# A change to a kernel

A Trainium2 kernel in Tile for eight cores. Each change is traced through the code before it is run; then its result is given, and at the end why.

## The inputs

From the reference program:

~~~python
D_MODEL = 2048
BATCH = 1
SEQ = 256
DEPTH = 1
N_Q_HEADS = 16
N_KV_HEADS = 2
HEAD_DIM = 64
Q_PER_KV = N_Q_HEADS // N_KV_HEADS
WINDOW = 128
BLOCK = 128
ATTN_WIDTH = N_Q_HEADS * HEAD_DIM
KV_WIDTH = N_KV_HEADS * HEAD_DIM
SSM_GROUP = 16
SSM_GROUPS = 32
SSM_WIDTH = SSM_GROUP * SSM_GROUPS
SSM_STATE = 64
DT_MIN = 0.001
DT_MAX = 0.1
D_FF = 5632
CONV_WIDTH = 3
RMS_EPS = 1e-6
IN_COLS = ATTN_WIDTH + 2 * KV_WIDTH + SSM_WIDTH + 2 * D_MODEL
SPLIT_POINTS = (ATTN_WIDTH, ATTN_WIDTH + KV_WIDTH, ATTN_WIDTH + 2 * KV_WIDTH,
                ATTN_WIDTH + 2 * KV_WIDTH + SSM_WIDTH,
                ATTN_WIDTH + 2 * KV_WIDTH + SSM_WIDTH + D_MODEL)
NEG_BIG = -1e30
kernel_name = "hybrid_swa_s5_convffn_block"
~~~

The reference program's inputs, by name, type and shape, before any split over the cores:

~~~text
x: bfloat16 [1, 256, 2048]
attn_norm_g: bfloat16 [1, 2048]
w_in: bfloat16 [1, 2048, 5888]
b_in: bfloat16 [1, 5888]
attn_sinks: bfloat16 [1, 16]
ssm_a_re: bfloat16 [1, 32, 64]
ssm_a_im: bfloat16 [1, 32, 64]
ssm_log_dt: bfloat16 [1, 32]
ssm_b_re: bfloat16 [1, 32, 64, 16]
ssm_b_im: bfloat16 [1, 32, 64, 16]
ssm_c_re: bfloat16 [1, 32, 16, 64]
ssm_c_im: bfloat16 [1, 32, 16, 64]
ssm_d: bfloat16 [1, 512]
w_glu: bfloat16 [1, 512, 1024]
b_glu: bfloat16 [1, 1024]
w_branch_attn: bfloat16 [1, 1024, 2048]
w_branch_ssm: bfloat16 [1, 512, 2048]
w_out: bfloat16 [1, 2048, 2048]
ffn_norm_g: bfloat16 [1, 2048]
w_up: bfloat16 [1, 2048, 11264]
conv_w: bfloat16 [1, 3, 5632]
conv_b: bfloat16 [1, 5632]
w_down: bfloat16 [1, 5632, 2048]
final_norm_g: bfloat16 [2048]
~~~

## The kernel

This version passes the check below. Parts that the changes do not touch are left out, as marked.

~~~python
import ml_dtypes
import numpy as np
from concourse import bass, mybir
from concourse.kernels.custom_comms.operand import DstId, remote_transfer
from concourse.libnrt import PhysicalAddress, get_dma_mask_from_physical, logical_to_physical_core_id
BF = mybir.dt.bfloat16
F32 = mybir.dt.float32
F16 = mybir.dt.float16
ACTF = mybir.ActivationFunctionType
OP = mybir.AluOpType
AX = mybir.AxisListType
POOL = mybir.EngineType.Pool
SHARD = ("core_a", "core_b", "hbm")
PI = float(np.pi)
MAGIC = 12582912.0
UP_TILES = (("g", 0), ("g", 128), ("g", 256), ("t", 384), ("g", 448), ("g", 576))
CH_Q, CH_K, CH_V, CH_U, CH_GA, CH_GS = 0, 1024, 1152, 1280, 1792, 3840
def input_shard_spec():
    return {
        "w_branch_attn": (None, None, SHARD),
        "w_branch_ssm": (None, None, SHARD),
        "w_out": (None, None, SHARD),
# ... lines 23 to 26 left out
        "final_norm_g": (SHARD,),
        "attn_sinks": (None, SHARD),
        "ssm_a_re": (None, SHARD, None),
        "ssm_a_im": (None, SHARD, None),
# ... lines 31 to 34 left out
        "ssm_c_im": (None, SHARD, None, None),
        "ssm_d": (None, SHARD),
    }
def exchange_plan(node_id_4):
    phys = [logical_to_physical_core_id(l, node_id_4, trn_type="TRN2") for l in range(128)]
    out = {}
    for lg, ps in enumerate(phys):
        base, me = lg - lg % 8, lg % 8
        taken, dsts = 0, []
# ... lines 44 to 55 left out
def kernel(tc, ins, outs):
    nc = tc.nc
    plans = [exchange_plan(0), exchange_plan(1)]
    x, out = ins["x"][0], outs[0][0]
    w_in, b_in = ins["w_in"][0], ins["b_in"]
    q_i, s_i = np.arange(128)[:, None], np.arange(256)[None, :]
    dist = q_i + 128 - s_i
# ... lines 63 to 70 left out
    hi = ((bits + 0x7FFF + ((bits >> 16) & 1)) & 0xFFFF0000).astype(np.uint32).view(np.float32)
    slopes_np = np.concatenate([hi, slopes - hi], axis=1) * np.ones((1, 1, 128), np.float32)
    ebt_np = np.concatenate([np.eye(128), np.arange(256)[None, :] * np.ones((128, 1))], axis=1).astype(ml_dtypes.bfloat16)
    ebt_d = nc.inline_tensor(np.ascontiguousarray(ebt_np), name="ebt_tab")
    misc_d = nc.inline_tensor(misc_np, name="misc_tab")
    slopes_d = nc.inline_tensor(np.ascontiguousarray(slopes_np).astype(ml_dtypes.bfloat16), name="slopes_tab")
    vec, act, gp, pe, sp = nc.vector, nc.scalar, nc.gpsimd, nc.tensor, nc.sync
    with tc.sbuf_pool(name="sb", bufs=1) as sb, tc.sbuf_pool(name="wk", bufs=2) as wk, \
            tc.psum_pool(name="ps", bufs=7) as ps, tc.psum_pool(name="pacc", bufs=1) as pacc:
        def S(shape, dt, name, tag=None):
            return sb.tile(shape, dt, name=name, tag=tag or name)
        def W(shape, dt, name, bufs=None):
            return wk.tile(shape, dt, name=name, tag=name, **({"bufs": bufs} if bufs else {}))
        def P(shape, dt=F32, name="mm"):
            return ps.tile(shape, dt, name=name, tag="mm")
        arA = S([128, 6144], BF, "arA")
        arB = S([128, 4096], BF, "arB")
        arC = S([128, 2, 8, 129], F32, "arC")
        arCb = arC[:].rearrange("p b r t -> p (b r t)").bitcast(BF)
        attn_all = arCb[:, 0:2048].rearrange("p (b r t) -> p b r t", b=2, r=8)
        y_all = arCb[:, 2048:3072].rearrange("p (b j t) -> p b j t", b=2, j=4)
        x3_all, x3_bf = arC, arCb.rearrange("p (b r t) -> p b r t", b=2, r=8)
        mg_all = S([128, 2, 8, 256], BF, "mg_all")
        x2_all = S([128, 2, 8, 129], F32, "x2_all")
# ... lines 95 to 97 left out
        wba = arA[:, 4096:6144].rearrange("p (j n) -> p j n", j=8)
        wgs = arB[:].rearrange("p (j n) -> p j n", j=16)
        recv = [arB, arC, mg_all, x2_all]
        with tc.collective(replica_groups=[list(range(8))], shared_outs=[t[:] for t in recv], sems=16) as cc, \
                tc.manual_schedule():
# ... lines 103 to 122 left out
            def gather(move, acquire):
                sem = sems.pop(0)
                for arm in tc.SwitchCoreId([POOL], n=256):
                    me, _, (ph, mask), total = plans[arm.node_id_4 & 1][arm.pa.phys]
                    pa = PhysicalAddress.from_phys(ph)
                    dst, src = move(me)
                    srcs.append(src)
                    cc.remote_dma_fused([remote_transfer(dst_ids=[DstId(rid=pa.rid, pnc=pa.pnc)], dma_engine_mask=mask,
                                                         remote_sem=sem.sem, src=src, dst=dst)], local_sem=done)
                    assert bin(mask).count("1") == 8
                    if me == 0:
                        cc.wait_inc(sem, total, acquire=acquire)
                sent.append(8)
# ... lines 136 to 141 left out
            zt = S([128, 512], BF, "zt")
            vr1 = S([10, 128], BF, "vr1")
            vr2 = S([14, 128], BF, "vr2")
            vr3 = S([24, 128], BF, "vr3")
            bglu = S([128, 1024], BF, "bglu")
            vec.memset(scr[:], 0.0)
            vec.memset(zt[:], 0.0)
            vec.memset(vr1[:], 0.0)
            vec.memset(vr2[:], 0.0)
            vec.memset(bglu[:], 0.0)
# ... lines 152 to 164 left out
            eye2 = S([128, 128], BF, "eye2")
            ones = S([128, 128], F32, "ones")
            row1 = S([128, 128], BF, "row1")
            onesb = S([128, 1], BF, "onesb")
            sp.dma_start(out=ebt[:], in_=ebt_d[:, :])
            with nc.allow_non_contiguous_dma(reason="small parameter vectors"):
                sp.dma_start(out=vr0[4:6, :].rearrange("s (g p) -> s g p", g=2),
                              in_=ins["ssm_log_dt"][:, :].rearrange("o (s g) -> (o s) g", g=2).unsqueeze(2).to_broadcast([2, 2, 64]))
                sp.dma_start(out=vr0[0:2, :], in_=ins["ssm_a_re"][0].rearrange("(s g) p -> s (g p)", s=2))
                sp.dma_start(out=vr0[2:4, :], in_=ins["ssm_a_im"][0].rearrange("(s g) p -> s (g p)", s=2))
                for b in range(2):
                    act.dma_start(out=xt[b][:], in_=x[b * 128:(b + 1) * 128, :])
                gp.dma_start(out=vrg[:], in_=ins["attn_norm_g"][:, :].rearrange("o (a n) -> (o a) n", n=128))
                gp.dma_start(out=misc[:], in_=misc_d[:, :])
                gp.dma_start(out=br[:], in_=ins["ssm_b_re"][0].rearrange("(s g) p h -> (g p) s h", s=2))
                gp.dma_start(out=bi[:], in_=ins["ssm_b_im"][0].rearrange("(s g) p h -> (g p) s h", s=2))
            gp.dma_start(out=cr[:], in_=ins["ssm_c_re"][0].rearrange("g h p -> (g h) p"))
            gp.dma_start(out=ci[:], in_=ins["ssm_c_im"][0].rearrange("g h p -> (g h) p"))
            pid = sp.partition_id()
            grp = (pid // 4) * 64
            w_in_k = w_in.rearrange("(j p) n -> p j n", p=128)
            wu64 = S([128, 16, 64], BF, "wu64")
            wkv = S([128, 16, 128], BF, "wkv")
            wq = S([128, 16, 128], BF, "wq")
            wo = S([128, 16, 256], BF, "wo")
            sp.dma_start(out=wu64[:], in_=w_in_k[:, :, bass.ds(pid * 64 + CH_U, 64)])
            sp.dma_start(out=vr1[2:3, 0:64], in_=b_in[:, bass.ds(pid * 64 + CH_U, 64)])
            sp.dma_start(out=vr1[1:2, 0:64], in_=b_in[:, bass.ds(grp + CH_K, 64)])
            sp.dma_start(out=wkv[:, :, 0:64], in_=w_in_k[:, :, bass.ds(grp + CH_K, 64)])
            sp.dma_start(out=vr1[1:2, 64:128], in_=b_in[:, bass.ds(grp + CH_V, 64)])
            sp.dma_start(out=vr1[0:1, :], in_=b_in[:, bass.ds(pid * 128, 128)])
            sp.dma_start(out=vr1[5:9, :], in_=slopes_d[bass.ds(pid, 1), :, :].rearrange("o p n -> (o p) n"))
            sp.dma_start(out=wkv[:, :, 64:128], in_=w_in_k[:, :, bass.ds(grp + CH_V, 64)])
            sp.dma_start(out=wq[:], in_=w_in_k[:, :, bass.ds(pid * 128, 128)])
            chain, marks = [], {}
            mk = S([128, 16], F32, "mk")
            def mark(name):
                marks[name] = gp.memset(mk[:, len(marks):len(marks) + 1], 0.0)
            def after(later, earlier, why):
                tc.add_manual_dep(later.ins, earlier.ins.name,
                                  mybir.DependencyInfo(mybir.DependencyClass.Sync, mybir.DependencyReason.DATA), reason=why)
            def wload(o, i, hold=None, depth=2):
                ld = sp.dma_start(out=o, in_=i)
                if len(chain) >= depth:
                    after(ld, chain[-depth], "limit the loads in flight")
                if hold:
                    after(ld, marks[hold], "let the exchange go first")
                chain.append(ld)
            HALVES = (slice(0, 8), slice(8, 16))
            wglu = S([128, 4, 1024], BF, "wglu")
            w_glu_k = ins["w_glu"][0].rearrange("(j p) n -> p j n", p=128)
            wbs = S([128, 4, 256], BF, "wbs")
            xo = S([128, 2, 256], BF, "xo")
            wo_k = ins["w_out"][0].rearrange("(j p) n -> p j n", p=128)
            wM = S([128, 16, 768], BF, "wM")
            wD = S([128, 16, 256], BF, "wD")
            w_up_k = ins["w_up"][0].rearrange("(j p) n -> p j n", p=128)
            for hs in HALVES:
                wload(wga[:, hs, :], w_in_k[:, hs, bass.ds(pid * 256 + CH_GA, 256)])
            sp.dma_start(out=vr2[10:12, :], in_=b_in[:, bass.ds(pid * 256 + CH_GA, 256)].rearrange("o (a n) -> (o a) n", n=128))
            sp.dma_start(out=vr2[12:14, :], in_=b_in[:, bass.ds(pid * 256 + CH_GS, 256)].rearrange("o (a n) -> (o a) n", n=128))
            sp.dma_start(out=vr2[0:2, :], in_=ins["ffn_norm_g"][:, :].rearrange("o (a n) -> (o a) n", n=128))
            sp.dma_start(out=bglu[0:1, :], in_=ins["b_glu"][:, :])
            cb = ins["conv_b"][:, :]
            sp.dma_start(out=vr3[0:3, :], in_=cb[:, 0:384].rearrange("o (a n) -> (o a) n", n=128))
            sp.dma_start(out=vr3[3:4, 64:128], in_=cb[:, 384:448])
            sp.dma_start(out=vr3[4:6, :], in_=cb[:, 448:704].rearrange("o (a n) -> (o a) n", n=128))
            for h in range(2):
                wload(wglu[:, 2 * h:2 * h + 2, :], w_glu_k[:, 2 * h:2 * h + 2, :])
            for t, (kind, f0) in enumerate(UP_TILES):
                lo = 64 if kind == "t" else 0
                sp.dma_start(out=vr3[6 + 3 * t:9 + 3 * t, lo:128], in_=ins["conv_w"][0, :, f0:f0 + 128 - lo])
            def load_branches():
                for i_, hs in enumerate(HALVES):
                    wload(wgs[:, hs, :], w_in_k[:, hs, bass.ds(pid * 256 + CH_GS, 256)], hold=None if i_ else "y0")
                wload(wba, ins["w_branch_attn"][0].rearrange("(j p) n -> p j n", p=128))
                wload(wbs[:], ins["w_branch_ssm"][0].rearrange("(j p) n -> p j n", p=128))
                wload(xo[:], x.rearrange("(b p) n -> p b n", p=128)[:, :, bass.ds(pid * 256, 256)])
                for hs in HALVES:
                    wload(wo[:, hs, :], wo_k[:, hs, :])
            gfin = S([128, 256], BF, "gfin")
            def load_up():
                for i_ in range(4):
                    hs = slice(4 * i_, 4 * i_ + 4)
                    wload(wM[:, hs, 0:448], w_up_k[:, hs, bass.ds(pid * 704, 448)], hold=None if i_ else "mg0")
                for i_ in range(4):
                    hs = slice(4 * i_, 4 * i_ + 4)
                    wload(wgA[:, hs, :], w_up_k[:, hs, bass.ds(pid * 704 + 5632, 384)])
                for hs in HALVES:
                    wload(wM[:, hs, 448:768], w_up_k[:, hs, bass.ds(pid * 704 + 5632 + 384, 320)])
                for hs in HALVES:
                    wload(wD[:, hs, :], w_up_k[:, hs, bass.ds(pid * 704 + 448, 256)])
                sp.dma_start(out=gfin[:], in_=ins["final_norm_g"][:].unsqueeze(0).to_broadcast([128, 256]))
            def load_down():
                for h in range(2):
                    for t, (kind, f0) in enumerate(UP_TILES):
                        n = 64 if kind == "t" else 128
                        cs = slice(h * 1024, h * 1024 + 1024)
                        wload(wd[t][0:n, cs], ins["w_down"][0, f0:f0 + n, cs], depth=4)
            act.activation(scr[:], scr[:], ACTF.Exp)
            act.dma_start(out=vr1[9:10, 0:64], in_=ins["ssm_d"][:, :])
            with nc.allow_non_contiguous_dma(reason="sinks"):
                act.dma_start(out=vr1[3:5, :], in_=ins["attn_sinks"][:, :].rearrange("o h -> h o").to_broadcast([2, 128]))
            def warm(n):
                wp = P([128, 512])
                for _ in range(n):
                    pe.matmul(wp[:], lhsT=zt[:, 0:128], rhs=zt[:], start=True, stop=True)
            warm(11)
            eyeh = S([128, 128], F16, "eyeh")
            vec.tensor_copy(eyeh[:], eyeb)
            gp.memset(row1[:], 0.0)
            gp.memset(row1[0:1, :], 1.0)
            gp.memset(ones[:], 1.0)
            gp.memset(onesb[:], 1.0)
            xT = S([128, 16, 256], F16, "xT")
            sqj = [W([128, 2048], F16, "xn") for _ in range(2)]
            ss = [S([128, 2], F32, f"ss{b}") for b in range(2)]
            rs = [S([128, 1], F32, f"rs{b}") for b in range(2)]
            dgx = [S([128, 128], F16, f"dgx{b}") for b in range(2)]
            def sumsq(b, dve):
                act.activation(sqj[b][:, 0:2048 - dve], xt[b][:, 0:2048 - dve], ACTF.Square, accum_out=ss[b][:, 0:1])
                if dve:
                    vec.tensor_tensor_reduce(out=sqj[b][:, 2048 - dve:], in0=xt[b][:, 2048 - dve:], in1=xt[b][:, 2048 - dve:],
                                             scale=1.0, scalar=0.0, op0=OP.mult, op1=OP.add, accum_out=ss[b][:, 1:2])
            def rstd(b):
                tot = ss[b][:, 0:1]
                if b == 0:
                    tot = rs[b][:]
                    vec.tensor_tensor(tot, ss[b][:, 0:1], ss[b][:, 1:2], OP.add)
                vec.tensor_scalar(rs[b][:], tot, 1.0 / 2048, 1e-6, OP.mult, OP.add)
                gp.tensor_tensor(rs[b][:], rs[b][:], nhalf[:], OP.pow)
            def dgx_(b):
                vec.tensor_scalar(dgx[b][:], eyeh[:], rs[b][:, 0:1], None, OP.mult)
            sumsq(0, 1024)
            rstd(0)
            v0_ps = P([128, 6], BF)
            pe.transpose(v0_ps[:], vr0[:], eyeb[0:6, 0:6])
            vt0 = S([128, 6], F32, "vt0")
            vec.tensor_copy(vt0[:], v0_ps[:])
# ... lines 304 to 312 left out
            SC = 2 * PI * 0.9999995
# ... lines 314 to 323 left out
            dgx_(0)
            vec.reciprocal(den, den)
            gp.tensor_tensor(rar, arf, den, OP.mult)
            gp.tensor_tensor(rai, aif, den, OP.mult)
            for s in range(2):
                vec.tensor_scalar(ak[:, s, :], tv, fr[:, s:s + 1], MAGIC, OP.mult, OP.add)
            gp.tensor_tensor(c1, sh, sh, OP.mult)
            gp.tensor_scalar(c1, c1, -2.0, 1.0, OP.mult, OP.add)
            vg_ps = P([128, 16], BF)
            pe.transpose(vg_ps[:], vrg[:], eyeb[0:16, 0:16])
            vtg = S([128, 16], F32, "vtg")
            vec.tensor_copy(vtg[:], vg_ps[:])
            warm(3)
            gp.tensor_tensor(ni, rm, sn, OP.mult)
            gp.tensor_tensor(nr, rm, c1, OP.mult)
            gp.tensor_scalar(nr, nr, -1.0, None, OP.add)
            gp.tensor_tensor(zre, nr, rar, OP.mult)
            gp.tensor_tensor(zim, ni, rar, OP.mult)
            gp.tensor_tensor(t0, ni, rai, OP.mult)
            gp.tensor_tensor(kk, nr, rai, OP.mult)
            gp.tensor_tensor(zre, zre, t0, OP.add)
            gp.tensor_tensor(zim, zim, kk, OP.subtract)
            def xtrans(b, groups, on_act):
                tsl = slice(b * 128, b * 128 + 128)
                for g in groups:
                    pt = P([128, 4, 128])
                    for j in range(4):
                        jj = 4 * g + j
                        pe.matmul(pt[:, j, :], lhsT=xt[b][:, jj * 128:jj * 128 + 128], rhs=dgx[b][:], start=True, stop=True)
                    if g in on_act:
                        for j in range(4):
                            act.activation(xT[:, 4 * g + j, tsl], pt[:, j, :], ACTF.Copy, scale=vtg[:, 4 * g + j:4 * g + j + 1])
                    else:
                        vec.tensor_tensor(xT[:, 4 * g:4 * g + 4, tsl], pt[:], vtg[:, 4 * g:4 * g + 4].unsqueeze(2).to_broadcast([128, 4, 128]), OP.mult)
            vt1_ps = P([128, 10], BF)
            vt1 = S([128, 10], F32, "vt1")
            xtrans(0, range(4), (1,))
            sumsq(1, 0)
            vec.tensor_scalar(ak, ak, -MAGIC, None, OP.add)
            for s in range(2):
                vec.scalar_tensor_tensor(ang[:, s, :], tv, fr[:, s:s + 1], ak[:, s, :], OP.mult, OP.subtract)
            warm(4)
            pe.transpose(vt1_ps[:], vr1[:], eyeb[0:10, 0:10])
            vec.tensor_copy(vt1[:], vt1_ps[:])
            act.activation(sinT, ang, ACTF.Sin, scale=SC)
            zb = [z.unsqueeze(2).to_broadcast([128, 2, 16]) for z in (zre, zim)]
            bt = S([128, 4, 2, 16], F32, "bt")
            bb = [S([128, 2, 4, 16], BF, f"bb{i}") for i in range(2)]
            gp.tensor_tensor(bt[:, 0], br[:], zb[0], OP.mult)
            gp.tensor_tensor(bt[:, 1], bi[:], zb[1], OP.mult)
            gp.tensor_tensor(bt[:, 2], bi[:], zb[0], OP.mult)
            gp.tensor_tensor(bt[:, 3], br[:], zb[1], OP.mult)
            gp.tensor_tensor(bt[:, 0], bt[:, 0], bt[:, 1], OP.subtract)
            gp.tensor_tensor(bt[:, 2], bt[:, 2], bt[:, 3], OP.add)
            rstd(1)
            for i in range(2):
                vec.tensor_tensor(bb[i][:], bt[:, 2 * i].unsqueeze(2).to_broadcast([128, 2, 4, 16]),
                                  bmask.unsqueeze(3).to_broadcast([128, 2, 4, 16]), OP.mult)
            dgx_(1)
            cz = [S([64, 4, 64], BF, f"cz{i}") for i in range(2)]
            for t, c in zip(cz, (cr, ci)):
                gp.tensor_tensor(t[:], c[:].unsqueeze(1).to_broadcast([64, 4, 64]), cmask.unsqueeze(2).to_broadcast([64, 4, 64]), OP.mult)
            snkf = vt1[:, 3:5]
            nsnk = S([128, 2], F32, "nsnk")
            vec.tensor_scalar(nsnk[:], snkf, -1.0, None, OP.mult)
            slp = S([128, 2], F32, "slp")
            vec.tensor_tensor(slp[:], vt1[:, 5:7], vt1[:, 7:9], OP.add)
            ddiag = S([64, 64], BF, "ddiag")
            vec.tensor_scalar(ddiag[:], eye[0:64, 0:64], vt1[0:64, 9:10], None, OP.mult)
            for h in range(2):
                gp.tensor_scalar(mb[:, h, :], negd, slp[:, h:h + 1], None, OP.mult)
            uT = S([64, 256], BF, "uT")
            kk2T = S([128, 256], F16, "kk2T")
            vT = S([128, 256], BF, "vT")
            qT = S([128, 256], F16, "qT")
            bu_ps = {}
            def proj(w, m, dst, tsl):
                for j in range(16):
                    pe.matmul(dst, lhsT=w[:, j, m], rhs=xT[:, j, tsl], start=(j == 0), stop=(j == 15))
            def u_proj(b):
                tsl = slice(b * 128, b * 128 + 128)
                u_ps = P([64, 128])
                proj(wu64, slice(0, 64), u_ps[:], tsl)
                act.activation(uT[:, tsl], u_ps[:], ACTF.Identity, bias=vt1[0:64, 2:3])
            def kv(b):
                tsl = slice(b * 128, b * 128 + 128)
                kv_ps = P([128, 128])
                proj(wkv, slice(0, 128), kv_ps[:], tsl)
                act.activation(kk2T[0:64, tsl], kv_ps[0:64, :], ACTF.Identity, bias=vt1[0:64, 1:2])
                act.activation(kk2T[64:128, tsl], kv_ps[0:64, :], ACTF.Identity, bias=vt1[0:64, 1:2])
                act.activation(vT[64:128, tsl], kv_ps[64:128, :], ACTF.Identity, bias=vt1[64:128, 1:2])
            def q(b):
                tsl = slice(b * 128, b * 128 + 128)
                q_ps = P([128, 128])
                proj(wq, slice(0, 128), q_ps[:], tsl)
                act.activation(qT[:, tsl], q_ps[:], ACTF.Identity, bias=vt1[:, 0:1])
            def bu_mm(b):
                tsl = slice(b * 128, b * 128 + 128)
                bu_ps[b] = pacc.tile([128, 2, 2, 128], F32, name="bu_ps", tag="acc")
                for i in range(2):
                    for s in range(2):
                        pe.matmul(bu_ps[b][:, i, s, :], lhsT=bw[:, i, s, :], rhs=uT[:, tsl], start=True, stop=True)
            bw = S([64, 2, 2, 128], BF, "bw")
            cw = S([128, 3, 2, 64], BF, "cw")
            bt_ps = P([64, 2, 2, 128], BF)
            ct_ps = P([128, 2, 2, 64], BF)
            u_proj(0)
            act.activation(ak, ang, ACTF.Abs)
            act.activation(cosT, ak, ACTF.Sin, scale=-SC, bias=hpi[:])
            act.activation(scr[:], scr[:], ACTF.Gelu)
            warm(4)
            for i in range(2):
                for s in range(2):
                    pe.transpose(bt_ps[:, i, s, :], bb[i][:, s].rearrange("p g h -> p (g h)"), eyeb)
            vec.tensor_copy(bw[:], bt_ps[:])
            bu_mm(0)
            for i in range(2):
                for s in range(2):
                    pe.transpose(ct_ps[:, i, s, :], cz[i][:, 2 * s:2 * s + 2, :].rearrange("p a n -> p (a n)"), eyeb[0:64, 0:64])
            xtrans(1, (0, 1), (0, 1))
            kv(0)
            q(0)
            xc = {}
            def tri(ap):
                return ap.unsqueeze(1).to_broadcast([128, 2, 2, 128])
            def four(ap):
                return ap.rearrange("p (i s t) -> p i s t", i=2, s=2)
            def scan_mults(b):
                tsl = slice(b * 128, b * 128 + 128)
                Pm, Qm = four(scan[:, b]), four(scan[:, 2 + b])
                vec.tensor_tensor(Qm, bu_ps[b][:], tri(sinT[:, :, tsl]), OP.mult)
                vec.tensor_tensor(Pm, bu_ps[b][:], tri(cosT[:, :, tsl]), OP.mult)
                vec.tensor_tensor(Pm[:, 0], Pm[:, 0], Qm[:, 1], OP.add)
                gp.tensor_tensor(Pm[:, 1], Pm[:, 1], Qm[:, 0], OP.subtract)
            def scan_run(b):
                Pm, wst, prev = four(scan[:, b]), four(scan[:, 4 + b]), four(scan[:, 4])
                for i in range(2):
                    for s in range(2):
                        init = 0.0 if b == 0 else prev[:, i, s, 127:128]
                        vec.tensor_tensor_scan(wst[:, i, s, :], rm[:, s:s + 1].to_broadcast([128, 128]), Pm[:, i, s, :], init, OP.mult, OP.add)
            def scan_turn(b):
                tsl = slice(b * 128, b * 128 + 128)
                wst = four(scan[:, 4 + b])
                xc[b] = [S([128, 2, 2, 128], BF, f"xc{b}{n}") for n in range(2)]
                vec.tensor_tensor(xc[b][0][:], wst, tri(cosT[:, :, tsl]), OP.mult)
                vec.tensor_tensor(xc[b][1][:], wst, tri(sinT[:, :, tsl]), OP.mult)
            gy = [S([64, 128], BF, f"gy{b}") for b in range(2)]
            y_ps = {}
            def y_out(b):
                tsl = slice(b * 128, b * 128 + 128)
                yp = P([64, 128])
                pe.matmul(yp[:], lhsT=ddiag[:], rhs=uT[:, tsl], start=True, stop=False)
                for s in range(2):
                    for n, (c_, t_, i_) in enumerate(((0, 0, 0), (2, 0, 1), (1, 1, 1), (2, 1, 0))):
                        pe.matmul(yp[:], lhsT=cw[:, c_, s, :], rhs=xc[b][t_][:, i_, s, :], start=False, stop=(s == 1 and n == 3))
                act.activation(gy[b][:], yp[:], ACTF.Gelu)
                send(lambda me, r, b=b: (y_all[(me % 2) * 64:(me % 2) * 64 + 64, b, me // 2, :], gy[b][:]), [y_all[:, b]])
                mark(f"y{b}")
# ... lines 482 to 490 left out
            def attn_scores(b):
                n_s = 128 * (b + 1)
                off = 256 - n_s
                sc = W([128, 2, 256], F32, "sc")
                ng = W([128, 2], F32, "ng")
                s_ps = [P([128, 256]) for _ in range(2)]
                for h in range(2):
                    hs = slice(h * 64, h * 64 + 64)
                    pe.matmul(s_ps[h][:, 0:n_s], lhsT=qT[hs, b * 128:(b + 1) * 128], rhs=kk2T[hs, 0:n_s], start=True, stop=True)
                for h in range(2):
                    vec.tensor_tensor_reduce(out=sc[:, h, 0:n_s], in0=s_ps[h][:, 0:n_s], in1=mb[:, h, off:256], scale=-0.125,
                                             scalar=nsnk[:, h:h + 1], op0=OP.add, op1=OP.min, accum_out=ng[:, h:h + 1])
                st[b] = (sc, ng, n_s)
            def attn_exp(b):
                sc, ng, n_s = st[b]
                rsum = W([128, 2], F32, "rsum")
                es = W([128, 2], F32, "es")
                pb = W([128, 2, 256], BF, "pb")
                for h in range(2):
                    act.activation(pb[:, h, 0:n_s], sc[:, h, 0:n_s], ACTF.Exp, bias=ng[:, h:h + 1], scale=-1.0, accum_out=rsum[:, h:h + 1])
                for h in range(2):
                    act.activation(es[:, h:h + 1], ng[:, h:h + 1], ACTF.Exp, bias=snkf[:, h:h + 1])
                st[b] = (pb, rsum, es)
            def attn_norm(b):
                pb, rsum, es = st[b]
                vec.tensor_tensor(rsum[:], rsum[:], es[:], OP.add)
                vec.reciprocal(rsum[:], rsum[:])
                dgr = W([128, 2, 128], F16, "dgr")
                for h in range(2):
                    vec.tensor_scalar(dgr[:, h, :], eyeh[:], rsum[:, h:h + 1], None, OP.mult)
                st[b] = (pb, dgr)
            def v_tok(b):
                v_ps = P([128, 64], BF)
                pe.transpose(v_ps[:], vT[64:128, b * 128:(b + 1) * 128], eyeb[64:128, 64:128])
                vec.tensor_copy(v_sb[:, b, :], v_ps[:])
            def attn_pt(b):
                pb, dgr = st[b]
                pT_ps = P([128, 4, 128])
                for h in range(2):
                    for sbk in range(b + 1):
                        pe.matmul(pT_ps[:, h * (b + 1) + sbk, :], lhsT=pb[:, h, sbk * 128:(sbk + 1) * 128], rhs=dgr[:, h, :], start=True, stop=True)
                pT = W([128, 4, 128], BF, "pT")
                act.activation(pT[:, 0:2 * (b + 1), :], pT_ps[:, 0:2 * (b + 1), :], ACTF.Copy)
                st[b] = pT
            def attn_pv(b):
                pT = st[b]
                o_ps = P([128, 128])
                for h in range(2):
                    for sbk in range(b + 1):
                        pe.matmul(o_ps[h * 64:(h + 1) * 64, :], lhsT=v_sb[:, sbk, :], rhs=pT[:, h * (b + 1) + sbk, :], start=(sbk == 0), stop=(sbk == b))
                act.activation(attnT[b][:], o_ps[:], ACTF.Copy)
                send(lambda me, r, b=b: (attn_all[:, b, me, :], attnT[b][:]), [attn_all[:, b]])
                mark(f"attn{b}")
            gth = {n: S([128, 2, 256], F32, f"gth_{n}") for n in "as"}
            gate_ps = {}
            def gate_mm(nm, b, m):
                if m == 0:
                    gate_ps[nm, b] = P([128, 2, 128])
                proj(wga if nm == "a" else wgs, slice(m * 128, m * 128 + 128), gate_ps[nm, b][:, m, :], slice(b * 128, b * 128 + 128))
            def gate_act(nm, b):
                row = 0 if nm == "a" else 2
                tsl = slice(b * 128, b * 128 + 128)
                for m in range(2):
                    act.activation(gth[nm][:, m, tsl], gate_ps[nm, b][:, m, :], ACTF.Tanh, bias=vth[:, row + m:row + m + 1], scale=0.5)
                if nm == "s":
                    gp.tensor_scalar(gth[nm][:, :, tsl], gth[nm][:, :, tsl], 0.5, 0.5, OP.mult, OP.add)
            def gate(nm, b):
                gate_mm(nm, b, 0)
                gate_mm(nm, b, 1)
                gate_act(nm, b)
# ... lines 561 to 566 left out
            def glu(b):
                gps, vps = P([128, 4, 128]), P([128, 4, 128])
                for dst, c0 in ((gps, 512), (vps, 0)):
                    for m in range(4):
                        c = slice(c0 + m * 128, c0 + m * 128 + 128)
                        pe.matmul(dst[:, m, :], lhsT=bglu[:, c], rhs=row1[:], start=True, stop=False)
                        for j in range(4):
                            pe.matmul(dst[:, m, :], lhsT=wglu[:, j, c], rhs=y_all[:, b, j, :], start=False, stop=(j == 3))
                gg = wk.tile([128, 4, 128], F32, name="gg", tag="sc", bufs=2)
                act.activation(gg[:], gps[:], ACTF.Tanh, scale=0.5)
                vec.scalar_tensor_tensor(ssm2[:, b], gg[:], 1.0, vps[:], OP.add, OP.mult)
            mg = [S([128, 2, 128], BF, f"mg{b}") for b in range(2)]
            def branch_attn(b):
                a_ps = P([128, 2, 128])
                for m in range(2):
                    for j in range(8):
                        pe.matmul(a_ps[:, m, :], lhsT=wba[:, j, m * 128:m * 128 + 128], rhs=attn_all[:, b, j, :], start=(j == 0), stop=(j == 7))
                m1 = W([128, 2, 128], F32, "m1")
                vec.scalar_tensor_tensor(m1[:], gth["a"][:, :, b * 128:b * 128 + 128], 1.0, a_ps[:], OP.add, OP.mult)
                return m1
            def branch_ssm(b, m1):
                s_ps = P([128, 2, 128])
                for m in range(2):
                    for j in range(4):
                        pe.matmul(s_ps[:, m, :], lhsT=wbs[:, j, m * 128:m * 128 + 128], rhs=ssm2[:, b, j, :], start=(j == 0), stop=(j == 3))
                m2 = W([128, 2, 128], F32, "m2")
                vec.tensor_tensor(m2[:], gth["s"][:, :, b * 128:b * 128 + 128], s_ps[:], OP.mult)
                vec.tensor_tensor(mg[b][:], m1[:], m2[:], OP.add)
                send(lambda me, r, b=b: (mg_all[:, b, me, :], mg[b][:].rearrange("p m t -> p (m t)")), [mg_all[:, b]])
                mark(f"mg{b}")
            x2t = [S([128, 256], F32, f"x2t{b}") for b in range(2)]
            x2f = [W([128, 2, 128], F32, "x2f") for _ in range(2)]
            def out_proj(b):
# ... lines 600 to 603 left out
                for m in range(2):
                    ms_ = slice(m * 128, m * 128 + 128)
                    pe.matmul(o_ps[:, m, :], lhsT=xo[:, b, ms_], rhs=eye2[:], start=True, stop=False)
                    for j in range(16):
                        pe.matmul(o_ps[:, m, :], lhsT=wo[:, j, ms_], rhs=mg_all[:, b, j // 2, (j % 2) * 128:(j % 2) * 128 + 128], start=False, stop=(j == 15))
                act.activation(sq2[:], o_ps[:], ACTF.Square, scale=0.5)
                for m in range(2):
                    vec.tensor_scalar(msgb[:, m * 128:m * 128 + 128], o_ps[:, m, :], vt2[:, m:m + 1], 0.5, OP.mult, OP.mult)
                ss_ps = P([128, 1])
                for m in range(2):
                    pe.matmul(ss_ps[:], lhsT=sq2[:, m, :], rhs=onesb[:], start=(m == 0), stop=(m == 1))
                vec.tensor_copy(msg[:, 128:129], ss_ps[:])
                act.activation(x2f[b][:], o_ps[:], ACTF.Copy, scale=0.5)
                send(lambda me, r, b=b, msg=msg: (x2_all[:, b, me, :], msg[:]), [x2_all[:, b]])
            def x2_token(b):
                xt_ps = P([128, 256])
                for m in range(2):
                    pe.transpose(xt_ps[:, m * 128:(m + 1) * 128], x2f[b][:, m, :], eye)
                act.copy(x2t[b][:], xt_ps[:])
            rsf = [S([128, 1], F32, f"rsf{b}") for b in range(2)]
            rsb = [S([128, 128], F32, f"rsb{b}") for b in range(2)]
            aa = [S([128, 384], BF, f"aa{b}") for b in range(2)]
            ab = [S([128, 256], BF, f"ab{b}") for b in range(2)]
            at = [S([128, 128], BF, f"at{b}") for b in range(2)]
            def ffn_scale(b):
                vec.tensor_reduce(rsf[b][:], x2_all[:, b, :, 128:129], AX.XY, OP.add)
                vec.tensor_scalar(rsf[b][:], rsf[b][:], 1.0 / 2048, 1e-6, OP.mult, OP.add)
                gp.tensor_tensor(rsf[b][:], rsf[b][:], nhalf[:], OP.pow)
                dg = W([128, 128], F32, "dg")
                vec.tensor_scalar(dg[:], eye, rsf[b][:, 0:1], None, OP.mult)
                return dg
            def up_mm(dst, w, c0, b):
                for j in range(16):
                    pe.matmul(dst, lhsT=w[:, j, c0:c0 + 128], rhs=x2_bf[:, b, j // 2, (j % 2) * 128:(j % 2) * 128 + 128],
                              start=(j == 0), stop=(j == 15))
            def up(b):
                dg = scales[b]
                late = []
                for t, (kind, f0) in enumerate(UP_TILES):
                    g_ps = P([128, 128])
                    if kind == "t":
                        up_mm(g_ps[:], wM, 384, b)
                        v_src, lo = g_ps[0:64, :], 64
                    else:
                        up_mm(g_ps[:], *((wgA, f0) if f0 < 384 else (wM, f0 + 64)), b)
                        lo = 0
                    if kind != "t":
                        v_ps = P([128, 128])
                        up_mm(v_ps[:], *((wM, f0) if f0 < 384 else (wD, f0 - 448)), b)
                        v_src = v_ps[:]
                    if t == 0:
                        r_ps = P([128, 128])
                        pe.matmul(r_ps[:], lhsT=ones[:], rhs=dg[:], start=True, stop=True)
                        vec.tensor_copy(rsb[b][:], r_ps[:])
                    n = 128 - lo
                    G, c = gbuf[t], b * 128
                    def cv(k):
                        return vt3[lo:, 6 + 3 * t + k:7 + 3 * t + k]
                    vec.tensor_tensor(G[lo:, c + 2:c + 130], g_ps[lo:, :], rsb[b][lo:, :], OP.mult)
                    y1 = W([128, 128], F32, "y1")
                    vec.tensor_scalar(y1[lo:, :], G[lo:, c + 2:c + 130], cv(2), vt3[lo:, t:t + 1], OP.mult, OP.add)
                    vec.scalar_tensor_tensor(y1[lo:, :], G[lo:, c + 1:c + 129], cv(1), y1[lo:, :], OP.mult, OP.add)
                    vec.scalar_tensor_tensor(y1[lo:, :], G[lo:, c:c + 128], cv(0), y1[lo:, :], OP.mult, OP.add)
                    gl = W([128, 128], F32, "gl")
                    act.activation(gl[0:n, :], y1[lo:, :], ACTF.Gelu)
                    dst = aa[b][:, t * 128:(t + 1) * 128] if t < 3 else at[b][0:64, :] if t == 3 else ab[b][:, (t - 4) * 128:(t - 3) * 128]
                    late.append((dst, v_src, gl[0:n, :]))
                    if t == 2 and b == 0:
                        out_proj(1)
                    for k in ([t - 1] if t else []) + ([5] if t == 5 else []):
                        vec.tensor_tensor(*late[k], OP.mult)
            scales, gbuf = {}, []
            dpart = []
            def down(b):
                sem = None
                for n in range(4):
                    d_ps = P([128, 512])
                    order = (0, 1, 2, 4, 3, 5)
                    for k, t in enumerate(order):
                        lhsT = aa[b][:, t * 128:(t + 1) * 128] if t < 3 else at[b][:] if t == 3 else ab[b][:, (t - 4) * 128:(t - 3) * 128]
                        w = wd[t][:]
                        pe.matmul(d_ps[:], lhsT=lhsT, rhs=w[:, n * 512:n * 512 + 512], start=(k == 0), stop=(k == 5))
                    dst = dpart[b][:, 2 * n:2 * n + 2, :].rearrange("p r n -> p (r n)")
                    if n % 2:
                        vec.tensor_copy(dst, d_ps[:])
                    else:
                        act.activation(dst, d_ps[:], ACTF.Copy)
                    if n % 2:
                        sem = send(lambda me, r, b=b: (d_all[:, b, me, :], dpart[b][:, r, :]), [d_all[:, b]] if n == 3 else None,
                                   to=range(4 * (n // 2), 4 * (n // 2) + 4), sem=sem)
                    if n == 1 and b == 0:
                        scales[1] = ffn_scale(1)
            def total(b):
                d_ps = pacc.tile([128, 256], F32, name="d_ps", tag="acc")
                for k in range(8):
                    pe.matmul(d_ps[:], lhsT=eyeb, rhs=d_all[:, b, k, :], start=(k == 0), stop=(k == 7))
                x3 = W([128, 256], F32, "x3")
                vec.scalar_tensor_tensor(x3[:], d_ps[:], rsf[b][:, 0:1], x2t[b][:], OP.mult, OP.add)
                msg = S([128, 129], F32, f"x3msg{b}")
                sq3 = wk.tile([128, 256], F32, name="sq3", tag="m1", bufs=2)
                act.activation(sq3[:], x3[:], ACTF.Square, accum_out=msg[:, 128:129])
                vec.tensor_tensor(msg[:].bitcast(BF)[:, 0:256], x3[:], gfin[:], OP.mult)
                gather(lambda me, b=b, msg=msg: (x3_all[:, b, me, :], msg[:]), [x3_all[:, b]])
            def final(b):
# ... lines 708 to 711 left out
                o = wk.tile([128, 8, 256], BF, name="o", tag="xn", bufs=2)
                for lo_, hi_, eng in ((0, 6, sp), (6, 8, act)):
                    src, dst = x3_bf[:, b, lo_:hi_, 0:256], o[:, lo_:hi_, :]
                    if eng is sp:
                        vec.tensor_scalar(dst, src, rs_[:, 0:1], None, OP.mult)
                    else:
                        act.activation(dst, src, ACTF.Copy, scale=rs_[:, 0:1])
                    eng.dma_start(out=out[b * 128:(b + 1) * 128, lo_ * 256:hi_ * 256], in_=dst.rearrange("p r n -> p (r n)"))
# ... lines 720 to 725 left out
            gate_mm("a", 0, 1)
            u_proj(1)
            v_tok(0)
            attn_norm(0)
# ... lines 730 to 735 left out
            load_branches()
            pe.transpose(vt2_ps[:], vr2[:], eyeb[0:14, 0:14])
            vec.tensor_copy(vt2[:], vt2_ps[:])
            vec.tensor_scalar(vth[:], vt2[:, 10:14], 0.5, None, OP.mult)
            scan_run(1)
            scan_turn(1)
            gate_act("a", 0)
            gate("s", 0)
            glu(0)
            y_out(1)
            act.activation(scr[:], scr[:], ACTF.Exp)
            branch_ssm(0, branch_attn(0))
            wgA = S([128, 16, 384], BF, "wgA", tag="ar_scan")
            load_up()
            q(1)
            attn_scores(1)
            attn_exp(1)
            v_tok(1)
            attn_norm(1)
            gate("a", 1)
            attn_pt(1)
            attn_pv(1)
            vt3_ps = P([128, 24], BF)
            pe.transpose(vt3_ps[:], vr3[:], eyeb[0:24, 0:24])
            vec.tensor_copy(vt3[:], vt3_ps[:])
            out_proj(0)
            gate("s", 1)
            glu(1)
            branch_ssm(1, branch_attn(1))
            gp.memset(arC[:, 0, :, 128:129], 2048.0)
            gp.memset(arC[:, 1], 2048.0)
            wd = [S([128, 2048], BF, f"wd{t}", tag=g) for t, g in enumerate(("wkv", "wq", "xt0", "xt1"))]
            wglu2 = S([128, 2, 2048], BF, "wd45", tag="wglu")
            wd += [wglu2[:, 0], wglu2[:, 1]]
            gp.memset(wd[3][64:128, :], 0.0)
            for b in range(2):
                gp.memset(at[b][64:128, :], 0.0)
            load_down()
            dp = S([128, 6144], BF, "dparts", tag="arA")
            dpart += [dp[:, 2048 * b:2048 * b + 2048].rearrange("p (r n) -> p r n", r=8) for b in range(2)]
            act.activation(scr[:], scr[:], ACTF.Gelu)
            gball = S([128, 6, 258], F32, "gbuf")
            gbuf += [gball[:, t, :] for t in range(6)]
            vec.memset(gball[:, :, 0:2], 0.0)
            warm(3)
            x2_token(0)
            scales[0] = ffn_scale(0)
            up(0)
            x2_token(1)
            down(0)
            up(1)
            total(0)
            down(1)
            warm(8)
            final(0)
            total(1)
            final(1)
            cc.wait_inc(done, sum(sent), acquire_for_writing=srcs, block_collective=True)
~~~

## The check

Each version is built for the chip and then run in the instruction-level simulator with its race detector on. The run must end, and the outputs must be finite and agree with the reference within bounds. A version can fail by a data race, a semaphore race, a deadlock, NaN or inf, wrong values, a read of memory that it has not written, or a refusal by the build. The simulator fills memory that was never written with NaN and refuses most reads of bytes that still belong to an earlier tile. Tile gives a tile its slot at its first write; tiles of one tag take their slots in the order in which the code first writes them, while other ready work may be reordered; a deadlock over slots is found when the kernel is built.

## Change 1, to the kernel above

~~~diff
--- before.py
+++ after.py
@@ -180,6 +180,7 @@
                 gp.dma_start(out=bi[:], in_=ins["ssm_b_im"][0].rearrange("(s g) p h -> (g p) s h", s=2))
             gp.dma_start(out=cr[:], in_=ins["ssm_c_re"][0].rearrange("g h p -> (g h) p"))
             gp.dma_start(out=ci[:], in_=ins["ssm_c_im"][0].rearrange("g h p -> (g h) p"))
+            gp.dma_start(out=vr1[9:10, 0:64], in_=ins["ssm_d"][:, :])
             pid = sp.partition_id()
             grp = (pid // 4) * 64
             w_in_k = w_in.rearrange("(j p) n -> p j n", p=128)
@@ -194,6 +195,8 @@
             sp.dma_start(out=vr1[1:2, 64:128], in_=b_in[:, bass.ds(grp + CH_V, 64)])
             sp.dma_start(out=vr1[0:1, :], in_=b_in[:, bass.ds(pid * 128, 128)])
             sp.dma_start(out=vr1[5:9, :], in_=slopes_d[bass.ds(pid, 1), :, :].rearrange("o p n -> (o p) n"))
+            with nc.allow_non_contiguous_dma(reason="sinks"):
+                sp.dma_start(out=vr1[3:5, :], in_=ins["attn_sinks"][:, :].rearrange("o h -> h o").to_broadcast([2, 128]))
             sp.dma_start(out=wkv[:, :, 64:128], in_=w_in_k[:, :, bass.ds(grp + CH_V, 64)])
             sp.dma_start(out=wq[:], in_=w_in_k[:, :, bass.ds(pid * 128, 128)])
             chain, marks = [], {}
@@ -221,6 +224,8 @@
             w_up_k = ins["w_up"][0].rearrange("(j p) n -> p j n", p=128)
             for hs in HALVES:
                 wload(wga[:, hs, :], w_in_k[:, hs, bass.ds(pid * 256 + CH_GA, 256)])
+            for hs in HALVES:
+                wload(wgs[:, hs, :], w_in_k[:, hs, bass.ds(pid * 256 + CH_GS, 256)])
             sp.dma_start(out=vr2[10:12, :], in_=b_in[:, bass.ds(pid * 256 + CH_GA, 256)].rearrange("o (a n) -> (o a) n", n=128))
             sp.dma_start(out=vr2[12:14, :], in_=b_in[:, bass.ds(pid * 256 + CH_GS, 256)].rearrange("o (a n) -> (o a) n", n=128))
             sp.dma_start(out=vr2[0:2, :], in_=ins["ffn_norm_g"][:, :].rearrange("o (a n) -> (o a) n", n=128))
@@ -229,14 +234,12 @@
             sp.dma_start(out=vr3[0:3, :], in_=cb[:, 0:384].rearrange("o (a n) -> (o a) n", n=128))
             sp.dma_start(out=vr3[3:4, 64:128], in_=cb[:, 384:448])
             sp.dma_start(out=vr3[4:6, :], in_=cb[:, 448:704].rearrange("o (a n) -> (o a) n", n=128))
-            for h in range(2):
-                wload(wglu[:, 2 * h:2 * h + 2, :], w_glu_k[:, 2 * h:2 * h + 2, :])
             for t, (kind, f0) in enumerate(UP_TILES):
                 lo = 64 if kind == "t" else 0
                 sp.dma_start(out=vr3[6 + 3 * t:9 + 3 * t, lo:128], in_=ins["conv_w"][0, :, f0:f0 + 128 - lo])
             def load_branches():
-                for i_, hs in enumerate(HALVES):
-                    wload(wgs[:, hs, :], w_in_k[:, hs, bass.ds(pid * 256 + CH_GS, 256)], hold=None if i_ else "y0")
+                for h in range(2):
+                    wload(wglu[:, 2 * h:2 * h + 2, :], w_glu_k[:, 2 * h:2 * h + 2, :], hold=None if h else "y0")
                 wload(wba, ins["w_branch_attn"][0].rearrange("(j p) n -> p j n", p=128))
                 wload(wbs[:], ins["w_branch_ssm"][0].rearrange("(j p) n -> p j n", p=128))
                 wload(xo[:], x.rearrange("(b p) n -> p b n", p=128)[:, :, bass.ds(pid * 256, 256)])
@@ -262,9 +265,6 @@
                         cs = slice(h * 1024, h * 1024 + 1024)
                         wload(wd[t][0:n, cs], ins["w_down"][0, f0:f0 + n, cs], depth=4)
             act.activation(scr[:], scr[:], ACTF.Exp)
-            act.dma_start(out=vr1[9:10, 0:64], in_=ins["ssm_d"][:, :])
-            with nc.allow_non_contiguous_dma(reason="sinks"):
-                act.dma_start(out=vr1[3:5, :], in_=ins["attn_sinks"][:, :].rearrange("o h -> h o").to_broadcast([2, 128]))
             def warm(n):
                 wp = P([128, 512])
                 for _ in range(n):
@@ -272,10 +272,6 @@
             warm(11)
             eyeh = S([128, 128], F16, "eyeh")
             vec.tensor_copy(eyeh[:], eyeb)
-            gp.memset(row1[:], 0.0)
-            gp.memset(row1[0:1, :], 1.0)
-            gp.memset(ones[:], 1.0)
-            gp.memset(onesb[:], 1.0)
             xT = S([128, 16, 256], F16, "xT")
             sqj = [W([128, 2048], F16, "xn") for _ in range(2)]
             ss = [S([128, 2], F32, f"ss{b}") for b in range(2)]
@@ -333,7 +329,7 @@
             pe.transpose(vg_ps[:], vrg[:], eyeb[0:16, 0:16])
             vtg = S([128, 16], F32, "vtg")
             vec.tensor_copy(vtg[:], vg_ps[:])
-            warm(3)
+            warm(5)
             gp.tensor_tensor(ni, rm, sn, OP.mult)
             gp.tensor_tensor(nr, rm, c1, OP.mult)
             gp.tensor_scalar(nr, nr, -1.0, None, OP.add)
@@ -362,7 +358,10 @@
             vec.tensor_scalar(ak, ak, -MAGIC, None, OP.add)
             for s in range(2):
                 vec.scalar_tensor_tensor(ang[:, s, :], tv, fr[:, s:s + 1], ak[:, s, :], OP.mult, OP.subtract)
-            warm(4)
+            warm(3)
+            u0_ps = P([64, 128])
+            for j in range(16):
+                pe.matmul(u0_ps[:], lhsT=wu64[:, j, :], rhs=xT[:, j, 0:128], start=(j == 0), stop=(j == 15))
             pe.transpose(vt1_ps[:], vr1[:], eyeb[0:10, 0:10])
             vec.tensor_copy(vt1[:], vt1_ps[:])
             act.activation(sinT, ang, ACTF.Sin, scale=SC)
@@ -390,6 +389,10 @@
             vec.tensor_tensor(slp[:], vt1[:, 5:7], vt1[:, 7:9], OP.add)
             ddiag = S([64, 64], BF, "ddiag")
             vec.tensor_scalar(ddiag[:], eye[0:64, 0:64], vt1[0:64, 9:10], None, OP.mult)
+            gp.memset(row1[:], 0.0)
+            gp.memset(row1[0:1, :], 1.0)
+            gp.memset(ones[:], 1.0)
+            gp.memset(onesb[:], 1.0)
             for h in range(2):
                 gp.tensor_scalar(mb[:, h, :], negd, slp[:, h:h + 1], None, OP.mult)
             uT = S([64, 256], BF, "uT")
@@ -427,7 +430,7 @@
             cw = S([128, 3, 2, 64], BF, "cw")
             bt_ps = P([64, 2, 2, 128], BF)
             ct_ps = P([128, 2, 2, 64], BF)
-            u_proj(0)
+            act.activation(uT[:, 0:128], u0_ps[:], ACTF.Identity, bias=vt1[0:64, 2:3])
             act.activation(ak, ang, ACTF.Abs)
             act.activation(cosT, ak, ACTF.Sin, scale=-SC, bias=hpi[:])
             act.activation(scr[:], scr[:], ACTF.Gelu)
@@ -746,6 +749,11 @@
             act.activation(scr[:], scr[:], ACTF.Exp)
             branch_ssm(0, branch_attn(0))
             wgA = S([128, 16, 384], BF, "wgA", tag="ar_scan")
+            wd3 = S([128, 2048], BF, "wd3", tag="xt1")
+            gp.memset(wd3[64:128, :], 0.0)
+            gp.memset(arC[:].rearrange("p b r t -> p (b r t)")[:, 1536:2064], 2048.0)
+            for b in range(2):
+                gp.memset(at[b][64:128, :], 0.0)
             load_up()
             q(1)
             attn_scores(1)
@@ -762,14 +770,10 @@
             gate("s", 1)
             glu(1)
             branch_ssm(1, branch_attn(1))
-            gp.memset(arC[:, 0, :, 128:129], 2048.0)
-            gp.memset(arC[:, 1], 2048.0)
-            wd = [S([128, 2048], BF, f"wd{t}", tag=g) for t, g in enumerate(("wkv", "wq", "xt0", "xt1"))]
+            gp.memset(arC[:, :, :, 128:129], 2048.0)
+            wd = [S([128, 2048], BF, f"wd{t}", tag=g) for t, g in enumerate(("wkv", "wq", "xt0"))] + [wd3]
             wglu2 = S([128, 2, 2048], BF, "wd45", tag="wglu")
             wd += [wglu2[:, 0], wglu2[:, 1]]
-            gp.memset(wd[3][64:128, :], 0.0)
-            for b in range(2):
-                gp.memset(at[b][64:128, :], 0.0)
             load_down()
             dp = S([128, 6144], BF, "dparts", tag="arA")
             dpart += [dp[:, 2048 * b:2048 * b + 2048].rearrange("p (r n) -> p r n", r=8) for b in range(2)]
@@ -777,7 +781,6 @@
             gball = S([128, 6, 258], F32, "gbuf")
             gbuf += [gball[:, t, :] for t in range(6)]
             vec.memset(gball[:, :, 0:2], 0.0)
-            warm(3)
             x2_token(0)
             scales[0] = ffn_scale(0)
             up(0)
~~~

### Trace

1. The diff, hunk by hunk.
 - The `ssm_d` row load into `vr1[9:10, 0:64]` goes from the Activation queue to the Pool queue.
 - The `attn_sinks` load into `vr1[3:5, :]` goes to the SP queue.
 - `wgs` (a view of `arB`) is loaded right after `wga`.
 - `wglu` moves into `load_branches`, the first half held on mark `y0`.
 - The memsets of `row1`, `ones`, `onesb` move behind `ddiag`.
 - `warm(3)` becomes `warm(5)`; `warm(4)` becomes `warm(3)`; a later `warm(3)` goes.
 - `u_proj(0)` is split: 16 matmuls into `u0_ps` (tag `mm`) before the `vt1` transpose, and the activation into `uT[:, 0:128]` at the old place.
 - `wd3` (tag `xt1`) and its zero half, the zero halves of `at`, and f32 columns 1536:2064 of `arC` are written before `load_up()`.
 - The late `arC` fill covers only `arC[:, :, :, 128:129]`.

2. `vr1` rows. Is every row still written before `pe.transpose(vt1_ps[:], vr1[:], ...)`? `vec.memset(vr1[:], 0.0)` is earlier. Rows 0, 1, 2, 5:9 are on SP as before, row 9 now on Pool, rows 3:5 on SP, all ahead of the transpose in the text. Both moved loads previously ran on a hardware queue, which cannot cast according to the Trainium skill's DMA page, so no cast is hidden in them; the Pool queue may issue plain copies. The sinks load keeps its non-contiguous permission. Tile gives the transpose waits on all of these DMAs, so row order is settled by completion.

3. `wgs` early. It fills all of `arB`: 16 × 256 = 4096 columns. Does a printed line use `arB` between the new place and `gate("s", 0)`? None does; `d_all`, whose definition is not printed, is first sent in `down(0)`, after `gate("s", 1)`. A peer's `d` send follows its own `up`, which needs x2 messages from every core, and each core's second x2 message follows its `branch_ssm(1, ...)`. For b=0, however, a peer needs only x2 of b=0, and `out_proj(0)` precedes `gate("s", 1)` in the text. Could an early `d` land on a `wgs` still being read? `up(0)` contains `out_proj(1)` at `t == 2`, which needs `mg_all[:, 1]` from every core, and that send follows `gate("s", 1)` through `m2`. So the chain closes, and the load time does not enter it. Lines 95–97 and 152–164 could define other views of `arB`; they are not visible.

4. The load chain. At depth 2: `wga` halves 0 and 1 are free, `wgs` half 0 waits for `wga` half 0, `wgs` half 1 for `wga` half 1. In `load_branches`, `wglu` half 0 waits for `wgs` half 0 and `marks["y0"]`; half 1 waits for `wgs` half 1; `wba` waits for `wglu` half 0. Could SP block on something that needs SP? `y0` follows `y_out(0)`, which needs `uT`, `cw`, `xc[0]` and none of the held loads. `glu(0)`, the first printed reader of `wglu`, comes after `load_branches()` in the text. No cycle appears. `wglu2` reuses tag `wglu` after `glu(1)`, unchanged.

5. The moved Pool memsets. First printed readers: `row1` in `glu`, `ones` in `up` at `t == 0`, `onesb` in `out_proj`; all executed later than `ddiag`. Lines 304–323 are partly unseen and rest unjudged. The overlapping writes `row1[:]` then `row1[0:1, :]` stand in the same order; the Trainium skill warns that Pool instructions are no barrier between cores, but Tile orders tracked overlaps, and partition 0 belongs to core 0 both times.

6. `u0_ps` and the slots. It is [64, 128] f32, 512 bytes, one bank of the seven. The first-write order is now: four `pt` tiles of `xtrans(0)`, the warm tile, `u0_ps`, `vt1_ps`, warm, `bt_ps`. Can PE wait for a slot that only later PE work frees? The `pt` tiles are freed by Vector (g = 0, 2, 3) and Activation (g = 1), whose instructions stand before `sumsq(1, 0)`. Warm tiles have no reader. At the transpose into `bt_ps`, at most `u0_ps` and `vt1_ps` with a warm tile need be live, since `u0_ps` waits for Activation: `sinT`, then the `uT` activation, needing `ang` and `vt1`. `ang` is on Vector before the `vt1` copy; that copy needs the PE transpose, which follows the 16 matmuls, which need `xT[:, 0:16, 0:128]` already written. Every arrow points backwards. The group opens at j = 0 and stops at j = 15 with nothing else in its bank. Operands equal those of `proj(wu64, slice(0, 64), ...)`, and `uT` and `vt1` exist under those names before the activation.

7. Removing `warm(3)` before `x2_token(0)` drops only matmuls on a tile that nobody reads; no wait goes with it.

8. `wd3`. Is `xt[1]` still wanted when its slot is taken? The printed readers are `sumsq(1, 0)` and `xtrans(1, ...)`. `u_proj(1)`, before the new lines, reads all of `xT[:, :, 128:256]`, so all four `xtrans(1)` groups must already be traced. The residual uses `xo`. The list still puts `wd3` at index 3, matching tile t = 3, whose load writes rows 0:64 while the memset wrote 64:128. `at[b]` gets rows 64:128 here and rows 0:64 in `up`; disjoint, complete before `down`.

9. The `arC` fill. In f32 columns, `attn_all` is 0:1024 and `y_all` is bf16 2048:3072, that is 1024:1536. The new early fill starts at 1536, so arriving `attn` and `y` messages for b = 1 touch no byte of it. Its end, 2064, equals 2 × 8 × 129.

10. Who reads what the old `arC[:, 1]` fill covered? Block b = 1 starts at 1032. Columns 1032:1536 now keep `y_all` data, except column 128 of each message. `gather` sends to one destination and only `me == 0` waits, so other cores run `final(1)` on local contents. Is that NaN or unwritten? `y_all` is wholly written: eight cores fill (64-row half, j) = 2 × 4 places for both b, with Gelu outputs in bf16, finite. Columns 1536:2064 hold 2048.0, finite as bf16 halves. All 16 sum columns are set by the late fill: for b = 1, r = 0 it is column 1160. On core 0, the x3 messages replace every column.

11. Could the late fill strike live data or an arriving x3 message? It stands after `glu(1)` and `branch_attn(1)`, the last readers of `y_all` and `attn_all`, so the write waits on PE. It is contained in the union of the old two memsets at the same place. The x3 sends need `d` from core 0, sent through Pool after its `down`; the added early fill is further upstream still. Its overlap with the late fill (r = 3 to 7 partly) is a tracked write after write of one tile.

12. Weighing. No printed line yields a fault. The riskiest new access is the early fill of `arC` beside incoming messages, closed by `arCb[:, 2048:3072]` ending at f32 column 1536; next is the kept `y_all` data in `final(1)`, closed by the late sum-column fill. The remaining doubt is an unseen use of `arB` or of `ones` and `row1` in left-out lines. The forecast is a pass.

Verdict before the run: it passes the check (chance of passing: 84 in 100).

### Result

The version passed the check.

## Why change 1 passed

A near version failed with a data race:

~~~text
concourse.bass_interp.WorkerRaceCondition: Worker process crashed during simulation: 1 (exit code 1)
Worker 1 raised bass_rust.RaceCondition: Multi-core race on arC_108: prior op issued by core 0, current op issued by core 1 (detected on core 0)
WRITE(arC_108) without proper synchronization with prior op WRITE(arC_108) which is core 0 Pool instruction #59, but this WRITE is only synchronized with core 0 Pool instructions through #58.
Prior Instruction I-2884 :  PL Memset wait:S[collective_1_88]>=16 out=[dt.float32@arC_108_set+128:[[2064, 128], [129, 8]]] mode=Const constant=1157627904  update:S[Pool_88]++1 layer=timed_kernel
[cut]
~~~

From that version to this one (the hunks that bear on the fault; 10 others are left out):

~~~diff
--- before.py
+++ after.py
@@ -749,4 +752,5 @@
             wd3 = S([128, 2048], BF, "wd3", tag="xt1")
             gp.memset(wd3[64:128, :], 0.0)
+            gp.memset(arC[:].rearrange("p b r t -> p (b r t)")[:, 1536:2064], 2048.0)
             for b in range(2):
                 gp.memset(at[b][64:128, :], 0.0)
@@ -767,4 +771,5 @@
             glu(1)
             branch_ssm(1, branch_attn(1))
+            gp.memset(arC[:, :, :, 128:129], 2048.0)
             wd = [S([128, 2048], BF, f"wd{t}", tag=g) for t, g in enumerate(("wkv", "wq", "xt0"))] + [wd3]
             wglu2 = S([128, 2, 2048], BF, "wd45", tag="wglu")
@@ -777,9 +782,6 @@
             gbuf += [gball[:, t, :] for t in range(6)]
             vec.memset(gball[:, :, 0:2], 0.0)
-            warm(3)
             x2_token(0)
             scales[0] = ffn_scale(0)
-            gp.memset(arC[:, 0, :, 128:129], 2048.0)
-            gp.memset(arC[:, 1], 2048.0)
             up(0)
             x2_token(1)
~~~

The easiest place to break was the late fill of `arC` against the x3 message that core 1 sends into core 0's `arC`. The near version had `gp.memset(arC[:, 0, :, 128:129], 2048.0)` after `scales[0] = ffn_scale(0)`. Its message names that memset (offset 128, `[129, 8]`) as Pool #59, and says that core 1's write is synchronized only through #58.

Core 1 reaches that write through `total(0)`, which waits for core 0's d message. That message's data rests on `ffn_scale(0)`: the Pool `pow` feeds `dg`, then `rsb`, `aa` and `dpart`. So #58 is likely this `pow`. The memset behind it fed nothing in the chain, and `ffn_scale(1)`, the next printed Pool compute after the two fills, comes after core 0's n = 1 send to cores 0 to 3.

Here `gp.memset(arC[:, :, :, 128:129], 2048.0)` stands after `branch_ssm(1, branch_attn(1))`, ahead of that `pow`, so the consumers' wait covers it. The early fill is further ahead. The kernel before the change had its fills there too.

The rule, from the message and the run that passed: a send issued later on Pool does not count as ordered behind a memset; a waited-for completion does. Whether a chip would corrupt data is not run.

The trace in hindsight. Step 11 decided it, but only in part. It asked the right question and answered "sent through Pool after its `down`"; the near version's fill also precedes those sends in the text, yet it raced. The missing link is the `pow` of `ffn_scale(0)` behind the fill. Its words "after its `down`" are also off: core 0's send to cores 0 to 3 is issued inside `down`, at n = 1. No other false step was found. Step 10's claim about other cores rested on left-out lines of `exchange_plan` and `final`; step 3 left `d_all` and other views of `arB` unseen. For the simulator, the pass settles the `wgs`, `wd3` and slot doubts.

To carry over. When a fill of a remotely written buffer moves, find a compute instruction behind it on the same engine whose completion feeds the message that releases the remote writer; later issue of that message did not suffice here.
